# A change to a kernel

A Trainium2 kernel in raw Bass. Each change is traced through the code before it is run; then its result is given, and at the end why.

## The inputs

From the reference program:

~~~python
D_MODEL = 1024
BATCH = 1
SEQ = 2048
DEPTH = 2
DEC_BATCH = 8
DEC_SEQ = 4
PAST_LEN = 4096
PAGE_SIZE = 128
HEAD_DIM = 128
H_A = 4
H_B = 4
H_C = 4
H_D = 4
W_A = H_A * HEAD_DIM
W_B = H_B * HEAD_DIM
W_C = H_C * HEAD_DIM
W_D = H_D * HEAD_DIM
CONV_W = 4
CHUNK = 64
Q_BLOCK = 128
D_BRANCHES = ((128, 1), (512, 4), (2048, 16))
D_WIN_MAX = 2048
RET_DECAY_EXP0 = 5.0
ALIBI_MAX_BIAS = 8.0
FORGET_BIAS_INIT = 3.0
EPS = 1e-6
N_EVEN = (DEPTH + 1) // 2
N_ODD = DEPTH // 2
EVEN_SPLITS = (W_A, W_A, W_A, W_A, H_A, H_A, W_B, W_B, W_B, W_B)
ODD_SPLITS = (W_C, W_C, W_C, W_C, H_C, W_D, W_D, W_D, W_D)
EVEN_IN = 4 * W_A + 2 * H_A + 4 * W_B
ODD_IN = 4 * W_C + H_C + 4 * W_D
kernel_name = 'hybrid_deltanet_retention_fox_dilated_step'
F32 = jnp.float32
~~~

The reference program's inputs, by name, type and shape:

~~~text
x_prompt: float32 [1, 2048, 1024]
x_sample: float32 [8, 4, 1024]
cache_fox_k: float32 [320, 1, 128, 4, 128]
cache_fox_v: float32 [320, 1, 128, 4, 128]
cache_fox_logf: float32 [320, 1, 128, 4]
page_table: int32 [8, 32]
cache_win_k: float32 [1, 8, 2048, 4, 128]
cache_win_v: float32 [1, 8, 2048, 4, 128]
state_delta: float32 [1, 8, 4, 128, 128]
state_delta_conv: float32 [1, 8, 3, 1536]
state_ret: float32 [1, 8, 4, 128, 128]
norm_even: float32 [1, 1024]
w_in_even: float32 [1, 1024, 4104]
conv_w: float32 [1, 4, 1536]
a_log: float32 [1, 4]
dt_bias: float32 [1, 4]
a_norm: float32 [1, 128]
b_norm: float32 [1, 512]
w_out_even: float32 [1, 1024, 1024]
norm_odd: float32 [1, 1024]
w_in_odd: float32 [1, 1024, 4100]
c_q_norm: float32 [1, 128]
c_k_norm: float32 [1, 128]
f_bias: float32 [1, 4]
d_q_norm: float32 [1, 128]
d_k_norm: float32 [1, 128]
w_out_odd: float32 [1, 1024, 1024]
~~~

## The kernel

This version passes the check below. Parts that the changes do not touch are left out, as marked.

~~~python
from contextlib import ExitStack
import numpy as np
import concourse.bass as bass
from concourse import mybir
from concourse.alu_op_type import AluOpType as ALU
F32 = mybir.dt.float32
I32 = mybir.dt.int32
ACT = mybir.ActivationFunctionType
X = mybir.AxisListType.X
P = 128
D_MODEL = 1024
KT = D_MODEL // P
T = 2048
TILES = T // P
B = 8
L = 4
# ... lines 17 to 21 left out
HD = H * P
G = 4
PAGE = 128
NPG = 32
NPHYS = 320
WBUF = 2048
WT = 7
# ... lines 29 to 36 left out
def shape_constants():
# ... lines 38 to 61 left out
    c["page_reset"] = np.broadcast_to((np.arange(H * NPG) % NPG != 0)[None, :], (P, H * NPG))
# ... lines 63 to 89 left out
    for h in range(H):
# ... lines 91 to 95 left out
        ds = s[None, :] - s[:, None]
        ret[h, :TS, 258:290] = np.where(same & (ds >= 0), np.exp(np.maximum(ds, 0) * lg[h]) * SCALE, 0)
# ... lines 98 to 101 left out
    reset[0, 0:T:P] = 0
    reset[0, T::L] = 0
    return {"c_pack": pack, "c_window": window, "c_ret": ret, "c_reset": reset}, names
RET = 324
def window_rows():
    g = np.arange(96)[:, None] * 16 + np.arange(4)[None, :]
    return np.concatenate([g.reshape(-1), np.arange(1536, 2048)])
def repeat(ap, axis, n):
    ap = ap.unsqueeze(axis)
    shape = list(ap.shape)
    shape[axis] = n
    return ap.broadcast_to(shape)
def clear(nc, sems):
    with nc.Block() as block:
        @block.gpsimd
        def _(pool):
            for s in sems[0::5]:
                pool.sem_clear(s)
        @block.vector
        def _(dve):
            for s in sems[1::5]:
                dve.sem_clear(s)
        @block.scalar
        def _(act):
            for s in sems[2::5]:
                act.sem_clear(s)
        @block.sync
        def _(sp):
            for s in sems[3::5]:
                sp.sem_clear(s)
        @block.tensor
        def _(pe):
            for s in sems[4::5]:
                pe.sem_clear(s)
class Chip:
    pass
def load_tokens(nc, k, io):
# ... lines 139 to 148 stand in the diff
                   (k.g_odd, io.norm_odd[0].rearrange("(k p) -> p k", p=P)),
                   (k.b_norm, io.b_norm[0].rearrange("(k p) -> p k", p=P)),
                   (k.vec[:, 0:1], io.a_norm[0].unsqueeze(1)), (k.vec[:, 1:2], io.c_q_norm[0].unsqueeze(1)),
                   (k.vec[:, 2:3], io.c_k_norm[0].unsqueeze(1)), (k.vec[:, 3:4], io.d_q_norm[0].unsqueeze(1)),
                   (k.vec[:, 4:5], io.d_k_norm[0].unsqueeze(1)),
                   (k.small[32:36, 0:1], io.a_log[0].unsqueeze(1)), (k.small[32:36, 1:2], io.dt_bias[0].unsqueeze(1)),
                   (k.small[0:4, 2:3], io.f_bias[0].unsqueeze(1)),
                   (k.pages, io.page_table.rearrange("b n -> (b n)").unsqueeze(0))]
        @block.sync
        def _(sp):
            sp.dma_start(k.pack, io.c_pack).then_inc(const_loaded, 16)
# ... lines 160 to 170 stand in the diff
        @block.tensor
        def _(pe):
            pe.wait_ge(const_loaded, 16)
            pe.wait_ge(rows_loaded, 32)
            for j in range(12):
                last = pe.transpose(k.ps[2][:, j * 28:(j + 1) * 28], conv_rows[:, j * P:(j + 1) * P], k.c("ident")[0:28, 0:28])
# ... lines 177 to 189 stand in the diff
        def _(dve):
            dve.wait_ge(rows_turned, 1)
            dve.tensor_copy(k.conv_cols.rearrange("p a b -> p (a b)"), k.ps[2][:, 0:336]).then_inc(rows_copied, 1)
            for t in range(TILES + 1):
                n = P if t < TILES else TS
                dve.wait_ge(x_turned, 2 * t + 1)
                dve.tensor_copy(k.xT[:, 0:4, t * P:t * P + n],
                                k.ps[0].rearrange("p (j n) -> p j n", j=4)[:, :, 0:n]).then_inc(left_copied, 1)
        @block.scalar
        def _(act):
            for t in range(TILES + 1):
                n = P if t < TILES else TS
                act.wait_ge(x_turned, 2 * t + 2)
                act.copy(k.xT[:, 4:8, t * P:t * P + n],
                         k.ps[1].rearrange("p (j n) -> p j n", j=4)[:, :, 0:n]).then_inc(right_copied, 1)
    clear(nc, [const_loaded, vec_loaded, *x_loaded, rows_loaded, rows_turned, rows_copied, x_turned, left_copied, right_copied])
def token_norms(nc, k, io):
    with ExitStack() as c:
        sem = lambda n: c.enter_context(nc.semaphore(n))
        squared, added, summed, logged, rooted = sem("squared"), sem("added"), sem("summed"), sem("logged_x"), sem("rooted")
        w_loaded, w_scaled = sem("w_loaded_first"), sem("w_scaled_first")
        load_weights, scale_weights = head_weights(k, io, "A", 0, w_loaded, w_scaled)
        sq = c.enter_context(nc.sbuf_tensor("sq", [P, 2, NT], F32))
        total = c.enter_context(nc.sbuf_tensor("sq_total", [P, NT], F32))
        block = c.enter_context(nc.Block())
        @block.sync
        def _(sp):
            load_weights(sp)
        @block.gpsimd
        def _(pool):
            scale_weights(pool)
        @block.scalar
        def _(act):
            for j in range(KT):
                if j >= 2:
                    act.wait_ge(added, j - 1)
                act.activation(sq[:, j % 2, :], k.xT[:, j, :], ACT.Square).then_inc(squared, 1)
            act.wait_ge(summed, 1)
            for n in range(NC):
                act.activation(total[:, n * CH:(n + 1) * CH], k.ps[n][:, 0:CH], ACT.Ln, bias=k.eps,
                               scale=1.0 / D_MODEL).then_inc(logged, 1)
# ... lines 231 to 248 left out
def row_gates_even(nc, k, io):
    with ExitStack() as c:
        sem = lambda n: c.enter_context(nc.semaphore(n))
# ... lines 252 to 254 left out
        turned, cols_ready, stored = sem("gates_turned"), sem("gate_cols"), sem("g_stored")
        w = c.enter_context(nc.sbuf_tensor("gw", [P, KT, 36], F32))
        rows = c.enter_context(nc.sbuf_tensor("rows", [36, NT], F32))
        tmp = c.enter_context(nc.sbuf_tensor("rtmp", [36, NT], F32))
        tmp2 = c.enter_context(nc.sbuf_tensor("rtmp2", [36, NT], F32))
        reset = c.enter_context(nc.sbuf_tensor("reset", [36, NT], F32))
# ... lines 261 to 263 left out
        def _(sp):
# ... lines 265 to 270 left out
            sp.dma_start(io.scr_g, rows[HI, :]).then_inc(stored, 16)
            sp.wait_ge(stored, 16)
        @block.vector
        def _(dve):
# ... lines 275 to 293 left out
            for half in range(2):
                dve.wait_ge(turned, half + 1)
# ... lines 296 to 311 left out
        def _(pe):
# ... lines 313 to 321 left out
            for half in range(2):
# ... lines 323 to 327 left out
                last.then_inc(turned, 1)
    clear(nc, [w_loaded, w_zero, w_scaled, row_ready, row_taken, a_step, d_step, turned, cols_ready, stored])
def head_weights(k, io, branch, col, w_loaded, w_scaled):
# ... lines 331 to 334 left out
    def sync(sp):
        for m in range(4):
            sp.dma_start(k.w[:, :, m * P:(m + 1) * P], wv[:, :, bass.ds(col + offs[m], P)]).then_inc(w_loaded, 16)
# ... lines 338 to 342 left out
def project_head(nc, k, io, c, branch, h, dst):
    sem = lambda n: c.enter_context(nc.semaphore(f"{n}_{branch}"))
# ... lines 345 to 358 left out
    def vector(dve, at):
        m, n = divmod(at, NC)
        dve.wait_ge(proj_ready, at + 1)
        for out, a, b in dst(m, n):
            r = k.rstd[:, n * CH + a:n * CH + b]
            src = k.ps[at % 2][:, a:b]
            if len(out.shape) == 3:
                r = r.rearrange("p (x y) -> p x y", y=L)
                src = src.rearrange("p (x y) -> p x y", y=L)
            last = dve.tensor_tensor(out, src, r, ALU.mult)
# ... lines 369 to 372 left out
def feature_sums(pe, k, src):
    for n in range(NC):
        last = pe.matmul(k.ps[SUMS + n][:, 0:CH], k.c("ones"), src[:, n * CH:(n + 1) * CH], start=True, stop=True)
# ... lines 376 to 378 left out
        self.eng, self.sem, self.n = eng, sem, 0
# ... lines 380 to 383 left out
def head_A(nc, k, io, h):
    with ExitStack() as c:
        sbuf = lambda n, s: c.enter_context(nc.sbuf_tensor(n, s, F32))[:]
        sem = lambda n: c.enter_context(nc.semaphore(n))
# ... lines 388 to 424 left out
        def _(sp):
            sp.dma_start(g_row, io.scr_g[bass.ds(h, 1), :].broadcast_to([P, NT])).then_inc(s["g_loaded"], 16)
            sp.wait_ge(s["conv_out"], 1)
            for m in range(3):
                col = bass.ds(h * P + m * HD, P)
# ... lines 430 to 433 left out
            sp.dma_start(S0, io.state_delta[0, :, bass.ds(h, 1), :, :].rearrange("b o k v -> k (b o) v")).then_inc(s["s_loaded"], 16)
# ... lines 435 to 437 left out
            sp.dma_start(io.out_delta_prompt[0, 0, bass.ds(h, 1)].rearrange("o k v -> (o k) v"), S[:, TILES % 2, :]).then_inc(s["out_stored"], 16)
            sp.wait_ge(s["sn_kept"], 1)
            sp.dma_start(io.out_delta_sample[0, :, bass.ds(h, 1), :, :].rearrange("b o k v -> k (b o) v"), S0).then_inc(s["out_stored"], 16)
            for i in range(2):
                sp.wait_ge(s["post_ready"], i + 1)
                sp.dma_start(io.scr_o[bass.ds(h, 1)].rearrange("o p n -> (o p) n")[:, parts[i]], O[:, parts[i]]).then_inc(s["out_stored"], 16)
# ... lines 444 to 448 left out
        def _(pe):
# ... lines 450 to 490 left out
            for gi, (t0, ng, w) in enumerate(groups):
# ... lines 492 to 509 left out
                def turn(bank, src):
                    if gi == 0 and src == 2:
                        pe.wait_ge(s["silu_done"], 3)
                    for i in range(ng):
                        last = pe.transpose(k.ps[bank][0:w, hs[i]], Q[:, src, tok[i]], k.c("ident"))
                    last.then_inc(s["rows_turned"], 1)
                def products(todo, by_act=False):
                    nonlocal used, used_s, step
                    for h2, half in enumerate(halves):
# ... lines 519 to 523 left out
                        for bank, lhs, rhs in todo:
                            for i in half:
                                dst = place(bank, h2)[0:w, (i - half.start) * w:(i - half.start + 1) * w]
                                if rhs is None:
                                    last = pe.transpose(dst, lhs[0:w, sl[i]], idn)
                                else:
                                    last = pe.matmul(dst, lhs[0:w, sl[i]], rhs[0:w, sl[i]], start=True, stop=True)
# ... lines 531 to 591 left out
        def _(dve):
            d = Order(dve, s["dve_order"])
            for m in range(3):
                dve.memset(raw[:, m, 0:3], 0.0)
                last = dve.tensor_copy(raw[:, m, 3 + T:].rearrange("p (b r) -> p b r", r=7)[:, :, 0:3],
                                       k.conv_cols[:, bass.ds(h + m * H, 1), 0:24].rearrange("p o (b r) -> p (o b) r", r=3))
            d.after(last)
            cw = k.cw_head
            for m in range(3):
                last = dve.tensor_copy(cw[:, m, :], k.conv_cols[:, bass.ds(h + m * H, 1), 24:28].rearrange("p o r -> p (o r)"))
            d.after(last)
            d.after(dve.tensor_copy(hcol[:, 0:2, :], k.gate_cols[:, :, bass.ds(h, 1), :].rearrange("p u o t -> p u (o t)")))
# ... lines 604 to 609 left out
            def convolve(m, taps):
# ... lines 611 to 613 left out
                for j in taps:
                    for out, src in pieces:
                        if j == 0:
                            last = dve.tensor_scalar(out, src(0), cw[:, m, 0:1], None, ALU.mult)
                        else:
                            last = dve.scalar_tensor_tensor(out, src(j), cw[:, m, j:j + 1], out, ALU.mult, ALU.add)
# ... lines 620 to 663 left out
            for gi, (t0, ng, w) in enumerate(groups):
# ... lines 665 to 671 left out
                row = g_row[0:w, t0:t0 + ng * w].rearrange("p (g n) -> p g n", g=ng)
# ... lines 673 to 675 left out
                d.after(dve.tensor_tensor(v3(X0), row, gcol, ALU.subtract))
# ... lines 677 to 719 left out
                cp = lambda dst, bank: (lambda h2, half: dve.tensor_copy(part(dst, half), made(bank, h2, half)))
                plus = lambda dst, src, bank: (lambda h2, half: dve.tensor_tensor(part(dst, half), part(src, half), made(bank, h2, half), ALU.add))
                times = lambda dst, src, m: (lambda h2, half: dve.tensor_tensor(part(dst, half), part(src, half), hmask(m, half), ALU.mult))
# ... lines 723 to 766 left out
        def _(act):
            a = Order(act, s["act_order"])
            for b in (h, h + H):
                for dst, src in ((io.out_win_k_sample, io.cache_win_k), (io.out_win_v_sample, io.cache_win_v)):
                    act.dma_start(dst[0, bass.ds(b, 1), 0:WBUF - L].rearrange("b (g r) h d -> (b g) (r h d)", g=28),
                                  src[0, bass.ds(b, 1), L:WBUF].rearrange("b (g r) h d -> (b g) (r h d)", g=28)).then_inc(k.windows_shifted, 16)
# ... lines 773 to 799 left out
            def copy_product(dst, scale=1.0):
                nonlocal made
                for h2 in range(2):
                    made += 1
                    act.wait_ge(s["product"], made)
                    act.activation(dst[:, h2 * 2 * P:(h2 + 1) * 2 * P], place(5, h2), ACT.Copy, scale=scale).then_inc(s["operand_s"], 1)
            def keep_u(tile):
                act.wait_ge(s["u_made"], tile + 1)
                act.copy(u, u_bank).then_inc(s["u_kept"], 1)
            def keep_o(tile):
                act.wait_ge(s["o_made"], tile + 1)
                act.copy(O[:, tile * P:(tile + 1) * P], o_bank).then_inc(s["o_kept"], 1)
# ... lines 812 to 817 left out
            for gi, (t0, ng, w) in enumerate(groups):
# ... lines 819 to 833 left out
                else:
# ... lines 835 to 837 left out
                    for dst in (None, N2, N4, N, None, NTr, None, NTr, None, NTr, None):
                        if dst is None:
                            made += 2
                        else:
                            copy_product(dst)
# ... lines 843 to 859 left out
            act.copy(u[0:TS, :], k.ps[0][0:TS, 0:P]).then_inc(s["u_kept"], 1)
            act.wait_ge(s["o_made"], TILES + 1)
            act.copy(O[:, T:NT], k.ps[1][:, 0:TS]).then_inc(s["o_kept"], 1)
# ... lines 863 to 867 left out
    clear(nc, w_sems + list(s.values()))
def head_B(nc, k, io, h):
    with ExitStack() as c:
        sbuf = lambda n, s: c.enter_context(nc.sbuf_tensor(n, s, F32))[:]
        sem = lambda n: c.enter_context(nc.semaphore(n))
# ... lines 873 to 894 left out
        def _(sp):
            sp.dma_start(ret, io.c_ret[bass.ds(h, 1)].rearrange("o p n -> (o p) n")).then_inc(s["ret_loaded"], 16)
            sp.dma_start(R0, io.state_ret[0, :, bass.ds(h, 1), :, :].rearrange("b o k v -> k (b o) v")).then_inc(s["r0_loaded"], 16)
# ... lines 898 to 900 left out
            sp.dma_start(io.out_ret_prompt[0, 0, bass.ds(h, 1)].rearrange("o k v -> (o k) v"), R[:, TILES % 2, :]).then_inc(s["stored_b"], 16)
            sp.wait_ge(s["rn_kept"], 1)
            sp.dma_start(io.out_ret_sample[0, :, bass.ds(h, 1), :, :].rearrange("b o k v -> k (b o) v"), R0).then_inc(s["stored_b"], 16)
            for i in range(2):
                sp.wait_ge(s["post_b"], i + 1)
                sp.dma_start(io.scr_o[bass.ds(h + H, 1)].rearrange("o p n -> (o p) n")[:, parts[i]], O[:, parts[i]]).then_inc(s["stored_b"], 16)
# ... lines 907 to 982 left out
        def _(dve):
            d = Order(dve, s["order_b"])
            dve.memset(R[:, 0, :], 0.0)
            dve.tensor_copy(bn, k.b_norm[:, bass.ds(h, 1)])
# ... lines 987 to 1043 left out
        def _(act):
# ... lines 1045 to 1055 left out
            for tile in range(TILES + 1):
                n = P if tile < TILES else TS
                act.wait_ge(s["o_made"], tile + 1)
                act.copy(O[:, tile * P:tile * P + n], k.ps[6 + tile % 2][:, 0:n]).then_inc(s["o_kept_b"], 1)
# ... lines 1060 to 1072 left out
    clear(nc, w_sems + list(s.values()))
def output_projection(nc, k, io, layer):
    with ExitStack() as c:
        sem = lambda n: c.enter_context(nc.semaphore(f"{n}_{layer}"))
        wout = c.enter_context(nc.sbuf_tensor(f"wout{layer}", [P, KT, D_MODEL], F32))[:]
# ... lines 1078 to 1083 left out
        sq, total = [c.enter_context(nc.sbuf_tensor(f"{n}{layer}", [P, w, CH], F32))[:] for n, w in (("osq", 2), ("ototal", NC))]
# ... lines 1085 to 1140 left out
        def _(act):
            def log_sums(n):
                act.wait_ge(sq_summed, n + 1)
                act.activation(total[:, n, :], k.ps[4 + n % 2][:, 0:CH], ACT.Ln, bias=k.eps, scale=1.0 / D_MODEL).then_inc(logged, 1)
# ... lines 1145 to 1164 left out
def row_gates_odd(nc, k, io):
    with ExitStack() as c:
        sem = lambda n: c.enter_context(nc.semaphore(n))
# ... lines 1168 to 1170 left out
        turned, cols_ready, stored = sem("f_turned"), sem("f_cols"), sem("f_stored")
        w = c.enter_context(nc.sbuf_tensor("fw", [P, KT, 4], F32))
        rows = c.enter_context(nc.sbuf_tensor("frows", [4, NT], F32))
        tmp = c.enter_context(nc.sbuf_tensor("ftmp", [4, NT], F32))
        one = c.enter_context(nc.sbuf_tensor("fones", [4, T], F32))
        block = c.enter_context(nc.Block())
        @block.sync
        def _(sp):
            sp.dma_start(w[:, :, :], io.w_in_odd[0].rearrange("(k p) c -> p k c", p=P)[:, :, 2048:2052]).then_inc(w_loaded, 16)
            sp.wait_ge(d_step, 4)
            sp.dma_start(io.scr_f, tmp[:, 0:T]).then_inc(stored, 16)
            sp.wait_ge(cols_ready, 1)
            sp.dma_start(io.out_fox_logf_prompt[0, 0].rearrange("(t p) h -> p t h", p=P), k.logf_cols[:, 0:TILES, :]).then_inc(stored, 16)
            sp.dma_start(io.out_fox_logf_sample.rearrange("b o l h -> (b o l) h"), k.logf_cols[0:TS, TILES, :]).then_inc(stored, 16)
            sp.wait_ge(stored, 48)
        @block.vector
        def _(dve):
# ... lines 1188 to 1202 left out
            dve.wait_ge(turned, 1)
# ... lines 1204 to 1213 left out
        def _(pe):
# ... lines 1215 to 1227 left out
            last.then_inc(turned, 1)
    clear(nc, [w_loaded, w_scaled, row_ready, row_taken, a_step, d_step, turned, cols_ready, stored])
def head_attention(nc, k, io, h, branch):
    with ExitStack() as c:
        sbuf = lambda n, s: c.enter_context(nc.sbuf_tensor(f"{n}{branch}", s, F32))[:]
        sem = lambda n: c.enter_context(nc.semaphore(f"{n}_{branch}"))
# ... lines 1234 to 1250 left out
        names = ["bias_loaded", "sq_done", "ss_done", "ln_done", "root_done", "normed", "gate_done", "kv_turned", "kv_kept",
                 "scores_made", "scores_kept", "max_ready", "exp_done", "wt_made", "wt_kept_v", "wt_kept_s", "o_made",
                 "recip_ready", "otok_ready", "o_turned", "o_done", "stored", "order", "gain_ready"]
# ... lines 1254 to 1265 left out
        def _(sp):
            src = io.scr_f[bass.ds(h, 1), :].broadcast_to([P, T]) if fox else io.c_window[bass.ds(h, 1)].rearrange("o p n -> (o p) n")
            sp.dma_start(bias, src).then_inc(s["bias_loaded"], 16)
# ... lines 1269 to 1272 left out
            for dst, ap in ((kout, ktok), (vout, vtok)):
                sp.dma_start(dst[:, bass.ds(h, 1), :].rearrange("(t p) o d -> p t (o d)", p=P), ap[:, 0:TILES, :]).then_inc(s["stored"], 16)
            if fox:
                for dst, ap in ((ks, ktok), (vs, vtok)):
                    sp.dma_start(dst[:, bass.ds(h, 1), :].rearrange("t o d -> t (o d)"), ap[0:TS, TILES, :]).then_inc(s["stored"], 16)
            else:
                for dst, ap in ((io.out_win_k_sample, ktok), (io.out_win_v_sample, vtok)):
                    for b in range(B):
                        sp.dma_start(dst[0, b, WBUF - L:WBUF, bass.ds(h, 1), :].rearrange("l o d -> l (o d)"), ap[b * L:(b + 1) * L, TILES, :]).then_inc(s["stored"], 16)
            sp.wait_ge(s["o_done"], TILES)
            sp.dma_start(io.scr_o[bass.ds(h + (0 if fox else H), 1)].rearrange("o p n -> (o p) n")[:, 0:T], O[:, 0:T]).then_inc(s["stored"], 16)
            sp.wait_ge(s["stored"], 16 * (2 + (2 if fox else 2 * B) + 1))
# ... lines 1285 to 1365 left out
        def _(dve):
# ... lines 1367 to 1369 left out
            for at in range(PROJ):
# ... lines 1371 to 1375 left out
                if at >= 3 * NC:
# ... lines 1377 to 1379 left out
                    for which, dst in ((0, ktok), (1, vtok)):
                        dve.wait_ge(s["kv_turned"], 2 * g + which + 1)
                        dve.tensor_copy(dst[0:w, 4 * g:4 * g + n, :], k.ps[5 + which][0:w, 0:n * P].rearrange("p (t d) -> p t d", t=n)).then_inc(s["kv_kept"], 1)
# ... lines 1383 to 1385 left out
            for which, src in ((0, Q[:, 0, T:NT]), (1, Q[:, 1, T:NT]), (2, Q[:, 3, T:NT])):
                dve.tensor_copy(keep[:, which, bass.ds(h, 1), :].rearrange("p o t -> p (o t)"), src)
            dve.tensor_copy((k.foxv if fox else k.winv)[:, bass.ds(h, 1), :].rearrange("t o d -> t (o d)"), vtok[0:TS, TILES, :])
# ... lines 1389 to 1427 left out
        def _(act):
# ... lines 1429 to 1444 left out
            for i in range(TILES):
                if i + 1 < TILES:
                    soft(i + 1)
                for ch in range(2, n_chunks[i]):
# ... lines 1449 to 1451 left out
                    act.copy(wt[:, at % 2, 0:n], k.ps[4 + at % 2][:, 0:n]).then_inc(s["wt_kept_s"], 1)
    clear(nc, w_sems + list(s.values()))
def sample_new_scores(nc, k, io):
    with ExitStack() as c:
        sem = lambda n: c.enter_context(nc.semaphore(n))
        prefix, dot, negated, centred = sem("new_prefix"), sem("new_dot"), sem("new_negated"), sem("new_centred")
        col = c.enter_context(nc.sbuf_tensor("newcol", [TS, H], F32))[:]
# ... lines 1459 to 1461 left out
            pe.matmul(k.ps[0][0:TS, 0:H], k.c("s_prefix")[0:TS, :], k.logf_cols[0:TS, TILES, :], start=True, stop=True).then_inc(prefix, 1)
            for f, keep in enumerate((k.foxs, k.wins)):
                for hh in range(H):
                    last = pe.matmul(k.ps[1 + f][0:TS, hh * TS:(hh + 1) * TS], keep[:, 1, hh, :], keep[:, 0, hh, :], start=True, stop=True)
                last.then_inc(dot, 1)
        @block.vector
        def _(dve):
            dve.memset(k.sc_all[:, :, :], -BIG)
            dve.memset(k.qpad[:, :, :, :], 0.0)
            dve.wait_ge(prefix, 1)
            dve.tensor_scalar(col, k.ps[0][0:TS, 0:H], -1.0, None, ALU.mult).then_inc(negated, 1)
            dve.wait_ge(dot, 2)
            dve.wait_ge(negated, 1)
            dve.tensor_tensor(k.snew[:, 0], k.ps[1][0:TS, 0:P].rearrange("p (h t) -> p h t", h=H), repeat(col, 2, TS), ALU.add).then_inc(centred, 1)
            dve.wait_ge(centred, 1)
            dve.tensor_tensor(k.snew[:, 0], k.snew[:, 0], repeat(k.c("s_bias")[0:TS, :], 1, H), ALU.add)
            dve.tensor_tensor(k.snew[:, 1], k.ps[2][0:TS, 0:P].rearrange("p (h t) -> p h t", h=H),
                              k.c("s_window")[0:TS, :].rearrange("p (h t) -> p h t", h=H), ALU.add)
    clear(nc, [prefix, dot, negated, centred])
def sample_attention(nc, k, io, b):
    with ExitStack() as c:
        sbuf = lambda n, s: c.enter_context(nc.sbuf_tensor(n, s, F32))[:]
        sem = lambda n: c.enter_context(nc.semaphore(n))
        RING = 4
        ITEMS = NPG + WT
        GR = 4 * H
        GROUPS = -(-ITEMS // G)
        FOX_GROUPS = NPG // G
        kring, kt = sbuf("kring", [P, RING, HD]), sbuf("kt", [P, 2, H, G * P])
        srow = sbuf("srow", [GR, 2, G * P])
        vwin = sbuf("vwin", [P, WT, HD])
        vslot = [k.big[:, i * HD:(i + 1) * HD] for i in range(28)] + [k.rstd[:, i * HD:(i + 1) * HD] for i in range(4)]
        pr = sbuf("pr", [P, NPG + 1 + WT + 1, GR])
        lfp = sbuf("lfp", [NPG, PAGE * H])
        lft, pre, later, fbias = [sbuf(n, [P, H * NPG]) for n in ("lft", "pre", "later", "fbias")]
        mx, sm, mrow, mdiag, rs = sbuf("mx", [P, 2, GR]), sbuf("sm", [P, 2, GR]), sbuf("mrow", [GR, 2]), sbuf("mdiag", [GR, 2, GR]), sbuf("rs", [P, 2, GR])
        ov, res = srow, sbuf("res", [P, 2, GR])
# ... lines 1499 to 1505 stand in the diff
        s = {n: sem(n) for n in names}
        block = c.enter_context(nc.Block())
        sc = k.sc_all
        kf, vf = io.cache_fox_k.rearrange("n o t h d -> n t (o h d)"), io.cache_fox_v.rearrange("n o t h d -> n t (o h d)")
        lf = io.cache_fox_logf.rearrange("n o t h -> n (o t h)")
        kw, vw = (a[0].rearrange("b r h d -> b r (h d)") for a in (io.cache_win_k, io.cache_win_v))
        by_act = lambda p: p % 2 == 1 or p >= 36
        kept_by = lambda p: ("kt_kept_s" if by_act(p) else "kt_kept_v", sum(by_act(x) == by_act(p) for x in range(p + 1)))
        in_group = lambda g: min(G, ITEMS - G * g)
        parts = (slice(0, NPG + 1), slice(NPG + 1, NPG + 2 + WT))
        scores_at = (k.ps[4], k.ps[5][:, 0:WT * GR])
        small = (k.ps[6], k.ps[7])
        def window_tile(src, i):
            if i < 3:
                return src[bass.ds(b, 1), 512 * i:512 * (i + 1), :].rearrange("o (g r) c -> (o g) r c", r=16)[:, 0:4, :]
            return src[bass.ds(b, 1), 1536 + P * (i - 3):1536 + P * (i - 2), :].rearrange("o r c -> (o r) c")
        def page_of(eng, p):
            return eng.value_load(k.pages[0:1, bass.ds(b * NPG + p, 1)], min_val=0, max_val=NPHYS - 1)
        @block.sync
        def _(sp):
            for p in range(ITEMS):
                if p >= RING:
                    sp.wait_ge(s["k_turned"], p - RING + 1)
# ... lines 1529 to 1535 stand in the diff
        def _(pe):
            def turn_keys(p):
                pe.wait_ge(k_loaded[p % RING], 16 * (p // RING + 1))
                if p >= 2:
                    name, count = kept_by(p - 2)
                    pe.wait_ge(s[name], count)
                for hh in range(H):
                    last = pe.transpose(k.ps[p % 2][:, hh * P:(hh + 1) * P], kring[:, p % RING, hh * P:(hh + 1) * P], k.c("ident"))
                last.then_inc(s["k_turned"], 1)
            def score(g):
                for p in range(G * g, G * g + in_group(g)):
                    name, count = kept_by(p)
                    pe.wait_ge(s[name], count)
                if g == 0:
                    pe.wait_ge(s["q_ready"], 1)
                if g >= 2:
                    pe.wait_ge(s["rows_kept"], g - 1)
                n = in_group(g) * P
                for hh in range(H):
                    last = pe.matmul(k.ps[2 + g % 2][0:GR, 0:n], k.qpad[:, int(g >= FOX_GROUPS), hh, :], kt[:, g % 2, hh, 0:n],
                                     start=(hh == 0), stop=(hh == H - 1))
                last.then_inc(s["rows_made"], 1)
            def turn_scores(g):
                pe.wait_ge(s["rows_kept"], g + 1)
                f = int(g >= FOX_GROUPS)
                for i in range(in_group(g)):
                    at = GR * (G * g + i - NPG * f)
                    last = pe.transpose(scores_at[f][:, at:at + GR], srow[:, g % 2, i * P:(i + 1) * P], k.c("ident")[0:GR, 0:GR])
                last.then_inc(s["scores_turned"], 1)
            def turn_maxima(f):
                pe.wait_ge(s["max_cols"], f + 1)
                pe.transpose(small[f][0:GR, 0:P], mx[:, f, :], k.c("ident")).then_inc(s["max_turned"], 1)
            def spread_maxima(f):
                pe.wait_ge(s["max_diag"], f + 1)
                pe.matmul(small[f][:, P:P + GR], k.c("ones")[0:GR, :], mdiag[:, f, :], start=True, stop=True).then_inc(s["max_made"], 1)
            def output(f):
                pe.wait_ge(s["sums_ready"], f + 1)
                pe.matmul(k.ps[2 + f][:, 0:GR], k.c("ones"), sm[:, f, :], start=True, stop=True).then_inc(s["sums_made"], 1)
                pe.wait_ge(s["ov_ready"], f + 1)
                for hh in range(H):
                    last = pe.matmul(k.ps[4 + f][:, 0:GR], ov[:, f, hh * P:(hh + 1) * P], k.c("ident")[0:GR, 0:GR],
                                     start=(hh == 0), stop=(hh == H - 1))
                last.then_inc(s["ot_made"], 1)
            for p in range(ITEMS):
                turn_keys(p)
                if p % G == 1 and p > G:
                    score(p // G - 1)
# ... lines 1583 to 1589 stand in the diff
                if p == NPG + 4:
                    pe.wait_ge(s["later_ready"], 1)
                    pe.matmul(k.ps[7][:, 0:P], k.c("later"), lft, start=True, stop=False)
                    pe.matmul(k.ps[7][:, 0:P], k.c("ones"), later, start=False, stop=True).then_inc(s["fbias_made"], 1)
            score(GROUPS - 1)
            turn_scores(GROUPS - 2)
            turn_maxima(0)
            turn_scores(GROUPS - 1)
            spread_maxima(0)
            pe.wait_ge(s["exp_done"], 1)
            for p in range(NPG):
                if p % VG == 0:
                    pe.wait_ge(v_loaded[p // VG], 16 * VG)
                pe.matmul(k.ps[0][0:GR, :], pr[:, p, :], vslot[p], start=(p == 0), stop=False)
                if p == 6:
                    turn_maxima(1)
                if p == 12:
                    spread_maxima(1)
            pe.matmul(k.ps[0][0:GR, :], pr[0:TS, NPG, :], k.foxv.rearrange("t h d -> t (h d)"), start=False, stop=True).then_inc(s["pv_made"], 1)
            pe.wait_ge(s["exp_done"], 2)
            pe.wait_ge(s["vw_loaded"], 16 * WT)
            for i in range(WT):
                pe.matmul(k.ps[1][0:GR, :], pr[:, NPG + 1 + i, :], vwin[:, i, :], start=(i == 0), stop=False)
            pe.matmul(k.ps[1][0:GR, :], pr[0:TS, NPG + 1 + WT, :], k.winv.rearrange("t h d -> t (h d)"), start=False, stop=True).then_inc(s["pv_made"], 1)
            output(0)
            output(1)
        def take_keys(eng, copy, p, kept):
            g = p // G
            eng.wait_ge(s["k_turned"], p + 1)
            if g >= 2 and p % G < 2:
                eng.wait_ge(s["rows_made"], g - 1)
            copy(kt[:, g % 2, :, (p % G) * P:(p % G + 1) * P], k.ps[p % 2].rearrange("p (h t) -> p h t", h=H)).then_inc(s[kept], 1)
        @block.vector
        def _(dve):
            d = Order(dve, s["order"])
            for f, keep in enumerate((k.foxs, k.wins)):
                for hh in range(H):
                    last = dve.tensor_copy(k.qpad[:, f, hh, L * hh:L * hh + L], keep[:, 0, hh, bass.ds(b * L, L)])
            last.then_inc(s["q_ready"], 1)
            for f, blk in ((0, NPG), (1, NPG + 1 + WT)):
                dve.tensor_copy(sc[0:TS, blk, :].rearrange("p (h q) -> p h q", h=H), k.snew[:, f, :, bass.ds(b * L, L)])
            for p in range(ITEMS):
                if not by_act(p):
                    take_keys(dve, dve.tensor_copy, p, "kt_kept_v")
# ... lines 1634 to 1637 left out
            dve.tensor_tensor(later.rearrange("p (h n) -> p h n", h=H), repeat(p3[:, :, NPG - 1], 2, NPG), p3, ALU.subtract).then_inc(s["later_ready"], 1)
# ... lines 1639 to 1644 left out
                d.after(dve.tensor_reduce(mrow[:, f:f + 1], small[f][0:GR, 0:P], X, ALU.max))
                dve.tensor_scalar(mdiag[:, f, :], k.c("ident")[0:GR, 0:GR], mrow[:, f:f + 1], None, ALU.mult).then_inc(s["max_diag"], 1)
                dve.wait_ge(s["max_made"], f + 1)
                n = parts[f].stop - parts[f].start
                dve.tensor_tensor(pr[:, parts[f], :], sc[:, parts[f], :], repeat(small[f][:, P:P + GR], 1, n), ALU.subtract).then_inc(s["shifted"], 1)
            def sums(f):
                dve.wait_ge(s["exp_done"], f + 1)
                dve.tensor_reduce(sm[:, f, :], pr[:, parts[f], :].rearrange("p n g -> p g n"), X, ALU.add).then_inc(s["sums_ready"], 1)
            dve.wait_ge(s["scores_turned"], FOX_GROUPS)
            d.after(dve.tensor_tensor(sc[:, 0:NPG, :].rearrange("p n (h q) -> p n h q", h=H), scores_at[0].rearrange("p (n h q) -> p n h q", n=NPG, h=H),
                                      repeat(fbias.rearrange("p (h n) -> p n h", h=H), 3, L), ALU.add))
            maxima(0)
            shift(0)
            dve.wait_ge(s["scores_turned"], GROUPS)
            d.after(dve.tensor_tensor(sc[:, NPG + 1:NPG + 1 + WT, :], scores_at[1].rearrange("p (n g) -> p n g", n=WT),
                                      k.c("window_past").rearrange("p (n g) -> p n g", n=WT), ALU.add))
            maxima(1)
            shift(1)
            sums(0)
            sums(1)
            for f in range(2):
                dve.wait_ge(s["pv_made"], f + 1)
                dve.tensor_tensor(ov[:, f, :], k.ps[f][0:GR, :], k.c("head_cols")[0:GR, :], ALU.mult).then_inc(s["ov_ready"], 1)
            for f, keep in enumerate((k.foxs, k.wins)):
                dve.wait_ge(s["sums_made"], f + 1)
                d.after(dve.reciprocal(rs[:, f, :], k.ps[2 + f][:, 0:GR]))
                dve.wait_ge(s["ot_made"], f + 1)
                d.after(dve.tensor_tensor(res[:, f, :], k.ps[4 + f][:, 0:GR], rs[:, f, :], ALU.mult))
                dve.tensor_tensor(k.osample[:, f * H:(f + 1) * H, bass.ds(b * L, L)], res[:, f, :].rearrange("p (h q) -> p h q", h=H),
                                  keep[:, 2, :, bass.ds(b * L, L)], ALU.mult)
        @block.scalar
        def _(act):
            def take_scores(g):
                act.wait_ge(s["rows_made"], g + 1)
                if g >= 2:
                    act.wait_ge(s["scores_turned"], g - 1)
                n = in_group(g) * P
# ... lines 1682 to 1688 stand in the diff
                if by_act(p):
                    take_keys(act, act.copy, p, "kt_kept_s")
                if p >= RING:
                    values(p - RING)
                if p % G == 1 and p > G:
                    take_scores(p // G - 1)
            for p in range(ITEMS - RING, ITEMS):
                values(p)
            take_scores(GROUPS - 1)
            for f in range(2):
                act.wait_ge(s["shifted"], f + 1)
                act.activation(pr[:, parts[f], :], pr[:, parts[f], :], ACT.Exp).then_inc(s["exp_done"], 1)
    clear(nc, k_loaded + v_loaded + list(s.values()))
def store_sample_heads(nc, k, io):
    with nc.semaphore("sample_stored") as stored:
        with nc.Block() as block:
            @block.sync
            def _(sp):
                sp.dma_start(io.scr_o[:, :, T:NT].rearrange("k p n -> p k n"), k.osample).then_inc(stored, 16)
                sp.wait_ge(stored, 16)
        clear(nc, [stored])
# ... lines 1710 to 1717 stand in the diff
            for t in range(TILES + 1):
                n = P if t < TILES else TS
                for half, taken in ((0, left), (1, right)):
                    if t >= 2:
                        pe.wait_ge(taken, t - 1)
                    for j in range(4):
                        last = pe.transpose(k.ps[half + 2 * (t % 2)][0:n, j * P:(j + 1) * P], k.xT[:, 4 * half + j, t * P:t * P + n], k.c("ident"))
                    last.then_inc(turned, 1)
        @block.vector
        def _(dve):
# ... lines 1728 to 1744 stand in the diff
                n = P if t < TILES else TS
# ... lines 1746 to 1754 stand in the diff
        k = Chip()
        width = io.c_pack.shape[1]
        k.xT, k.rstd = sb("xT", [P, KT, NT]), sb("rstd", [P, NT])
        k.pack = sb("pack", [P, width])
        k.c = lambda n: k.pack[:, const_names[n][0]:const_names[n][0] + const_names[n][1]]
        k.big = sb("big", [P, 4 * NT + KT * 4 * P + NT])
        k.qkvz = k.big[:, 0:4 * NT].rearrange("p (m n) -> p m n", m=4)
        k.w = k.big[:, 4 * NT:4 * NT + KT * 4 * P].rearrange("p (k n) -> p k n", k=KT)
        k.qd = k.big[:, 4 * NT + KT * 4 * P:]
        k.conv_cols, k.cw_head = sb("conv_cols", [P, 12, 28]), sb("cw_head", [P, 3, 4])
        k.gate_cols, k.logf_cols = sb("gate_cols", [P, 2, H, TILES + 1]), sb("logf_cols", [P, TILES + 1, H])
        k.g_even, k.g_odd, k.b_norm = sb("g_even", [P, KT]), sb("g_odd", [P, KT]), sb("b_norm", [P, H])
        k.vec, k.small, k.pages = sb("vec", [P, 5]), sb("small", [36, 4]), sb("pages", [1, B * NPG], I32)
        k.eps, k.one, k.zero = sb("eps", [P, 1]), sb("one", [P, 1]), sb("zero", [P, 324])
        k.ps4 = c.enter_context(nc.psum_tensor("ps0123", [P, 4 * 512], F32))[:]
        k.ps = [k.ps4[:, i * 512:(i + 1) * 512] for i in range(4)]
        k.ps += [c.enter_context(nc.psum_tensor(f"ps{i}", [P, 512], F32))[:] for i in range(4, 8)]
        with nc.semaphore("windows_shifted") as windows_shifted:
            k.windows_shifted = windows_shifted
            with nc.Block() as block:
                @block.vector
                def _(dve):
                    dve.memset(k.eps, EPS)
                    dve.memset(k.one, 1.0)
                    dve.memset(k.zero, 0.0)
                    dve.memset(k.small, 0.0)
            with nc.allow_non_contiguous_dma(reason="a few thousand single words, once"):
                load_tokens(nc, k, io)
            token_norms(nc, k, io)
            row_gates_even(nc, k, io)
            if stop > 1:
                with nc.Fori(0, H) as h:
                    head_A(nc, k, io, h)
            if stop > 2:
                with nc.Fori(0, H) as h:
                    head_B(nc, k, io, h)
            if stop > 3:
# ... lines 1792 to 1802 left out
            if stop > 6:
                k.qpad = sb("qpad", [P, 2, H, 4 * H])
                k.sc_all = sb("sc_all", [P, NPG + 1 + WT + 1, 4 * H])
# ... lines 1806 to 1819 left out
_OUTS = [("y_prompt", (1, T, D_MODEL)), ("y_sample", (B, L, D_MODEL)),
# ... lines 1821 to 1881 left out
def declare(nc, inputs):
# ... lines 1883 to 1892 left out
    tensors["scr_f"] = nc.dram_tensor("scr_f", (H, T), F32).ap()
# ... lines 1894 to 1903 left out
~~~

## The check

Each version is built for the chip and then run in the instruction-level simulator with its race detector on. The run must end, and the outputs must be finite and agree with the reference within bounds. A version can fail by a data race, a semaphore race, a deadlock, NaN or inf, wrong values, a read of memory that it has not written, or a refusal by the build. The simulator fills memory that was never written with NaN and refuses most reads of bytes that still belong to an earlier tile.

## Change 1, to the kernel above

~~~diff
--- before.py
+++ after.py
@@ -139,10 +139,11 @@
     with ExitStack() as c:
         sem = lambda n: c.enter_context(nc.semaphore(n))
         const_loaded, vec_loaded = sem("const_loaded"), sem("vec_loaded")
-        x_loaded = [sem("x_loaded0"), sem("x_loaded1")]
+        SLOTS = 4
+        x_loaded = [sem(f"x_loaded{i}") for i in range(SLOTS)]
         rows_loaded, rows_turned, rows_copied = sem("rows_loaded"), sem("rows_turned"), sem("rows_copied")
         x_turned, left_copied, right_copied = sem("x_turned"), sem("left_copied"), sem("right_copied")
-        xrow = c.enter_context(nc.sbuf_tensor("xrow", [P, 2, D_MODEL], F32))
+        xrow = c.enter_context(nc.sbuf_tensor("xrow", [P, SLOTS, D_MODEL], F32))
         conv_rows = c.enter_context(nc.sbuf_tensor("conv_rows", [28, 3 * HD], F32))
         block = c.enter_context(nc.Block())
         vectors = [(k.g_even, io.norm_even[0].rearrange("(k p) -> p k", p=P)),
@@ -160,11 +161,11 @@
             sp.dma_start(conv_rows[0:24, :], io.state_delta_conv[0].rearrange("b r c -> (b r) c")).then_inc(rows_loaded, 16)
             sp.dma_start(conv_rows[24:28, :], io.conv_w[0]).then_inc(rows_loaded, 16)
             for t in range(TILES + 1):
-                if t >= 2:
-                    sp.wait_ge(x_turned, 2 * (t - 1))
+                if t >= SLOTS:
+                    sp.wait_ge(x_turned, 2 * (t - SLOTS + 1))
                 src = io.x_prompt[0, t * P:(t + 1) * P, :] if t < TILES else io.x_sample.rearrange("b l d -> (b l) d")
                 n = P if t < TILES else TS
-                sp.dma_start(xrow[0:n, t % 2, :], src).then_inc(x_loaded[t % 2], 16)
+                sp.dma_start(xrow[0:n, t % SLOTS, :], src).then_inc(x_loaded[t % SLOTS], 16)
             for dst, src in vectors:
                 sp.dma_start(dst, src).then_inc(vec_loaded, 16)
             sp.wait_ge(vec_loaded, 16 * len(vectors))
@@ -177,13 +178,13 @@
             last.then_inc(rows_turned, 1)
             for t in range(TILES + 1):
                 n = P if t < TILES else TS
-                pe.wait_ge(x_loaded[t % 2], 16 * (t // 2 + 1))
+                pe.wait_ge(x_loaded[t % SLOTS], 16 * (t // SLOTS + 1))
                 for half, copied in ((0, left_copied), (1, right_copied)):
                     if t >= 1:
                         pe.wait_ge(copied, t)
                     for j in range(4):
                         kk = 4 * half + j
-                        last = pe.transpose(k.ps[half][:, j * P:j * P + n], xrow[0:n, t % 2, kk * P:(kk + 1) * P],
+                        last = pe.transpose(k.ps[half][:, j * P:j * P + n], xrow[0:n, t % SLOTS, kk * P:(kk + 1) * P],
                                             k.c("ident")[0:n, 0:n])
                     last.then_inc(x_turned, 1)
         @block.vector
@@ -1499,7 +1500,7 @@
         k_loaded = [sem(f"k_loaded{i}") for i in range(RING)]
         VG = 8
         v_loaded = [sem(f"v_loaded{i}") for i in range(NPG // VG)]
-        names = ["vw_loaded", "lf_loaded", "k_turned", "kt_kept_v", "kt_kept_s", "rows_made", "rows_kept",
+        names = ["vw_loaded", "lf_loaded", "lf_loaded_s", "k_turned", "kt_kept_v", "kt_kept_s", "rows_made", "rows_kept",
                  "scores_turned", "q_ready", "lf_turned", "later_ready", "fbias_made", "max_cols", "max_turned",
                  "max_diag", "max_made", "shifted", "exp_done", "sums_ready", "sums_made", "pv_made", "ov_ready", "ot_made",
                  "order"]
@@ -1529,7 +1530,8 @@
                 if p < NPG:
                     page = page_of(sp, p)
                     sp.dma_start(kring[:, p % RING, :], kf[bass.ds(page, 1)].rearrange("o t c -> (o t) c")).then_inc(k_loaded[p % RING], 16)
-                    sp.dma_start(lfp[p:p + 1, :], lf[bass.ds(page, 1), :]).then_inc(s["lf_loaded"], 16)
+                    if p % 2 == 0:
+                        sp.dma_start(lfp[p:p + 1, :], lf[bass.ds(page, 1), :]).then_inc(s["lf_loaded"], 16)
                 else:
                     sp.dma_start(kring[:, p % RING, :], window_tile(kw, p - NPG)).then_inc(k_loaded[p % RING], 16)
         @block.tensor
@@ -1583,7 +1585,8 @@
                 if p % G == 3 and p > G:
                     turn_scores(p // G - 1)
                 if p == NPG + 2:
-                    pe.wait_ge(s["lf_loaded"], 16 * NPG)
+                    pe.wait_ge(s["lf_loaded"], 16 * NPG // 2)
+                    pe.wait_ge(s["lf_loaded_s"], 16 * NPG // 2)
                     for hh in range(H):
                         last = pe.transpose(k.ps[6][:, hh * NPG:(hh + 1) * NPG], lfp.rearrange("p (t h) -> p h t", h=H)[:, hh, :], k.c("ident")[0:NPG, 0:NPG])
                     last.then_inc(s["lf_turned"], 1)
@@ -1682,7 +1685,10 @@
                 act.copy(srow[:, g % 2, 0:n], k.ps[2 + g % 2][0:GR, 0:n]).then_inc(s["rows_kept"], 1)
             def values(p):
                 if p < NPG:
-                    act.dma_start(vslot[p], vf[bass.ds(page_of(act, p), 1)].rearrange("o t c -> (o t) c")).then_inc(v_loaded[p // VG], 16)
+                    page = page_of(act, p)
+                    act.dma_start(vslot[p], vf[bass.ds(page, 1)].rearrange("o t c -> (o t) c")).then_inc(v_loaded[p // VG], 16)
+                    if p % 2:
+                        act.dma_start(lfp[p:p + 1, :], lf[bass.ds(page, 1), :]).then_inc(s["lf_loaded_s"], 16)
                 else:
                     act.dma_start(vwin[:, p - NPG, :], window_tile(vw, p - NPG)).then_inc(s["vw_loaded"], 16)
             for p in range(ITEMS):
@@ -1710,8 +1716,9 @@
 def write_tokens(nc, k, io):
     with ExitStack() as c:
         sem = lambda n: c.enter_context(nc.semaphore(n))
-        turned, left, right, stored = sem("y_turned"), sem("y_left"), sem("y_right"), [sem("y_stored0"), sem("y_stored1")]
-        row = c.enter_context(nc.sbuf_tensor("yrow", [P, 2, D_MODEL], F32))
+        SLOTS = 4
+        turned, left, right, stored = sem("y_turned"), sem("y_left"), sem("y_right"), [sem(f"y_stored{i}") for i in range(SLOTS)]
+        row = c.enter_context(nc.sbuf_tensor("yrow", [P, SLOTS, D_MODEL], F32))
         block = c.enter_context(nc.Block())
         @block.tensor
         def _(pe):
@@ -1728,17 +1735,17 @@
             for t in range(TILES + 1):
                 n = P if t < TILES else TS
                 dve.wait_ge(turned, 2 * t + 1)
-                if t >= 2:
-                    dve.wait_ge(stored[t % 2], 16 * (t // 2))
-                dve.tensor_copy(row[0:n, t % 2, 0:512], k.ps[2 * (t % 2)][0:n, :]).then_inc(left, 1)
+                if t >= SLOTS:
+                    dve.wait_ge(stored[t % SLOTS], 16 * (t // SLOTS))
+                dve.tensor_copy(row[0:n, t % SLOTS, 0:512], k.ps[2 * (t % 2)][0:n, :]).then_inc(left, 1)
         @block.scalar
         def _(act):
             for t in range(TILES + 1):
                 n = P if t < TILES else TS
                 act.wait_ge(turned, 2 * t + 2)
-                if t >= 2:
-                    act.wait_ge(stored[t % 2], 16 * (t // 2))
-                act.copy(row[0:n, t % 2, 512:1024], k.ps[1 + 2 * (t % 2)][0:n, :]).then_inc(right, 1)
+                if t >= SLOTS:
+                    act.wait_ge(stored[t % SLOTS], 16 * (t // SLOTS))
+                act.copy(row[0:n, t % SLOTS, 512:1024], k.ps[1 + 2 * (t % 2)][0:n, :]).then_inc(right, 1)
         @block.sync
         def _(sp):
             for t in range(TILES + 1):
@@ -1746,9 +1753,9 @@
                 sp.wait_ge(left, t + 1)
                 sp.wait_ge(right, t + 1)
                 dst = io.out_y_prompt[0, t * P:t * P + n, :] if t < TILES else io.out_y_sample.rearrange("b l d -> (b l) d")
-                sp.dma_start(dst, row[0:n, t % 2, :]).then_inc(stored[t % 2], 16)
-            sp.wait_ge(stored[0], 16 * 9)
-            sp.wait_ge(stored[1], 16 * 8)
+                sp.dma_start(dst, row[0:n, t % SLOTS, :]).then_inc(stored[t % SLOTS], 16)
+            for i in range(SLOTS):
+                sp.wait_ge(stored[i], 16 * len(range(i, TILES + 1, SLOTS)))
 def build(nc, io, const_names, stop=99):
     with ExitStack() as c:
         sb = lambda n, s, dt=F32: c.enter_context(nc.sbuf_tensor(n, s, dt))[:]
~~~

### Trace

1. The hunks in diff order.
   - `load_tokens`: `xrow` goes from 2 to 4 slots of `D_MODEL` fp32, and `x_loaded` from 2 to 4 semaphores.
   - Its sync block: the reuse wait becomes `2 * (t - SLOTS + 1)`, with slot and semaphore `t % SLOTS`.
   - Its tensor block: the wait is `16 * (t // SLOTS + 1)` on slot `t % SLOTS`. Banks ps[0] and ps[1] are unchanged.
   - `sample_attention` names: adds `lf_loaded_s`.
   - Its sync block: the `lfp` row DMA runs only for even `p`.
   - Its tensor block at `p == NPG + 2`: two waits, each `16 * NPG // 2`.
   - Its scalar block, `values(p)`: `page` is loaded once, and odd `p` also fills row `p` of `lfp`.
   - `write_tokens`: `yrow` and `stored` go to 4 slots, with the waits and the final drain adapted.

2. `load_tokens`, writing side. For t = 0..3 nothing waits, and the four slots are fresh. At t = 4, `sp.wait_ge(x_turned, 2 * (t - SLOTS + 1))` is a wait for 2, and both halves of tile 0 have been transposed by then, so slot 0 is free. At t = 9 the wait is 12, meaning tiles 0..5 are turned, and slot 1 last held tile 5. At t = 16 the wait is 26, so tiles 0..12 are turned, and slot 0 last held tile 12. The reuse wait is exact.

3. `load_tokens`, reading side. Tile 0 waits x_loaded[0] >= 16, tile 6 waits x_loaded[2] >= 32, tile 16 waits x_loaded[0] >= 80. Could two DMAs in flight share a semaphore, so that partial increments of the later one meet the wait? The DMA of tile t + 4 is issued only after tile t has been read, which follows its full count. One DMA per semaphore is in flight. The clear list holds `*x_loaded`, so the two new semaphores are cleared too.

4. Space in `load_tokens`. The two buffers take 4*1024*4 = 16384 bytes plus `conv_rows` 1536*4 = 6144, together 22528 per partition. `token_norms` runs over the same outer allocations with `sq` 2*2080*4 = 16640 and `sq_total` 8320, together 24960. The passing code already fits more than the enlarged scope needs.

5. `sample_attention`, semaphore bookkeeping. `s = {n: sem(n) for n in names}` creates `lf_loaded_s`, and `clear(nc, k_loaded + v_loaded + list(s.values()))` clears it. Sync issues 16 even rows, so `lf_loaded` ends at 256. Scalar issues the 16 odd rows 1, 3, ..., 31, so `lf_loaded_s` ends at 256. `16 * NPG // 2` is 512 // 2 = 256, so both counts agree and all 32 rows are covered. Both queues write disjoint rows, and the transposes wait for full counts, so data order holds if the waits can be met.

6. Can the second wait be met at its place? The scalar loop is `for p in range(ITEMS)` with ITEMS = 39: first `if by_act(p): take_keys(...)`, then `if p >= RING: values(p - RING)`. With RING = 4, `values(1)` is issued at p = 5, `values(3)` at p = 7, and `values(31)` at p = 35. After the p = 34 trip the odd rows issued are 1..29, which are 15 DMAs, or 240.

7. The scalar trip p = 35. `by_act = lambda p: p % 2 == 1 or p >= 36` is true for 35. So `take_keys(act, act.copy, 35, "kt_kept_s")` runs before `values(31)`, and its first instruction is `eng.wait_ge(s["k_turned"], p + 1)`, meaning k_turned >= 36. That increment is the one from `turn_keys(35)` on the tensor engine.

8. The tensor trip p = 34. `turn_keys(34)` brings k_turned to 35. Then 34 % 4 = 2, so neither the score branch nor the turn branch runs, and `p == NPG + 2` holds. The engine meets `pe.wait_ge(s["lf_loaded"], 256)`, then `pe.wait_ge(s["lf_loaded_s"], 256)`. `turn_keys(35)` stands behind that block in the next trip.

9. Question: is there another source of the sixteenth increment or of the 36th `k_turned`? `lf_loaded_s` is incremented only inside `values`. `values(31)` is called only from the trip p = 35, since the tail loop covers `range(ITEMS - RING, ITEMS)` = 35..38, the window tiles. `k_turned` is incremented only in `turn_keys`. So scalar at p = 35 needs k_turned = 36 from the tensor engine, while tensor at p = 34 needs 256 from scalar and can see only 240. Each instruction stream runs its waits in order, so neither side can go round: a cycle.

10. Why did the former placing not close one? Sync loads row 31 at its trip p = 31, after `sp.wait_ge(s["k_turned"], 28)`, which is met well before the tensor trip 34. The half that stays on sync, last row 30, is still safe: its wait is k_turned >= 27. The fault lies only in the odd rows, which lag the key loop by RING trips on the scalar queue.

11. Is the tensor engine certain to arrive there? `turn_keys(34)` needs kept_by(32), a window tile with even `p`, kept on the vector engine, and slot 34 % 4 = 2, loaded after k_turned >= 31. Score group 7 is issued at p = 33 and needs keys 28..31, kept at trips up to 31 on both engines. Scalar at p = 33 takes key 33, calls `values(29)` and `take_scores(7)`, whose rows_made >= 8 comes from that p = 33 score. Nothing earlier blocks, and the data does not matter.

12. `write_tokens`. Vector and scalar at t = 4 wait stored[0] >= 16, at t = 9 stored[1] >= 32, at t = 16 stored[0] >= 64; tile 12 was the fourth store on slot 0, so 64 is right. The drain uses len(range(i, 17, 4)) = 5, 4, 4, 4, totalling 17 stores. PSUM banks remain `half + 2 * (t % 2)`, guarded by `taken >= t - 1`. `yrow` is 16 KiB, less than the 32 KiB `wout` of `output_projection`. No fault here.

13. Weighing: the token loads and stores hold. In the first call of `sample_attention` the tensor engine waits at page step 34 for row 31, whose DMA stands behind a scalar wait on page step 35 of the tensor engine. This happens on every schedule, before any wrong byte could be read. The forecast is a deadlock.

Verdict before the run: it deadlocks (chance of passing: 2 in 100).

### Result

The version deadlocked.

~~~text
DeadlockException: Deadlock detected!
simulate(): machine quiescent with 18 timeline(s) still parked — deadlock:
  Core 0: ACT waits for PE, PE waits for ACT.
  The program has branches, so an instruction said to be still to come may never run.
  Core 0: ACT is stuck at I-9520 (TensorCopy, kernel.py:1624): k_turned (Sem160) is 35 and must be >= 36. PE I-
~~~

## Trying a fix

Step 9 found this cycle: ACT's `k_turned` at 35, needing 36, is `take_keys(35)` ahead of `values(31)`; the message is cut before PE's wait, by the trace `lf_loaded_s`. The repair must place that wait after `turn_keys(35)`; one step later suffices and keeps the split queues.

~~~diff
--- before.py
+++ after.py
@@ -1585,5 +1585,5 @@
                 if p % G == 3 and p > G:
                     turn_scores(p // G - 1)
-                if p == NPG + 2:
+                if p == NPG + 3:
                     pe.wait_ge(s["lf_loaded"], 16 * NPG // 2)
                     pe.wait_ge(s["lf_loaded_s"], 16 * NPG // 2)
~~~

At step 35 `turn_keys(35)` gives 36, so ACT takes key 35 and issues row 31, reaching 256. `turn_scores(7)` needs only `rows_kept` 8, from ACT's step 33. The vector engine's last key is 34, so `lf_turned` can still lead to `later_ready` before the tensor engine waits for it at step 36. No space or count changes. The left-out vector lines around `lf_turned` and a fault hidden behind the deadlock are the remaining risks, both small. Chance of passing: 91 in 100.

The patched version passed the check.

The pass confirms that the wait one page step later can be met; the patched version was not run on a chip. The patch cures the cycle and keeps the split queues. It gives up one page step between the `lfp` transposes and the wait for `later_ready`. The try's "must" is too strong: by the printed waits, issuing each odd row in the scalar trip of its own page would let the wait stay at step 34, since row 31 would then stand behind `k_turned` 32; this was not run. The forecast guessed at left-out vector lines; the run agrees.

## Why change 1 failed

The rule comes from the code: each engine runs its waits in order, so a wait has to stand after everything on its own queue that the awaited increment needs. Before the change SP issued all 32 rows, with no wait on PE later than `k_turned` 28, so PE's wait at step 34 could be met. The debugging-hangs page of the Trainium skill names unsatisfiable semaphore waits as a cause of hangs, so a chip would hang too; not run there.

The trace in hindsight. Steps 6 to 9 decided it, and the message agrees with them. Step 9's claim on increments covers printed lines; some vector lines are left out, but the result agrees. The deadlock bears out that the run reaches PE's trip 34, as step 11 argued. The pass of the patched version, which keeps the four-slot buffers in `load_tokens` and `write_tokens`, agrees with steps 2 to 4 and 12 in the simulator.

To carry over. When DMAs move to another engine's queue, find the trip at which the last awaited one is issued there, list the waits ahead of it on that queue, and check that each can be met, also through other engines, without anything that stands behind the awaiting engine's own wait.
